# A change to a kernel

A Trainium2 kernel in raw Bass. Each change is traced through the code before it is run; then its result is given, and at the end why.

## The inputs

From the reference program:

~~~python
D_MODEL = 1024
BATCH = 1
SEQ = 512
DEPTH = 2
DEC_BATCH = 8
DEC_SEQ = 1
PAST_LEN = 2048
PAGE_SIZE = 128
N_EVEN = (DEPTH + 1) // 2
N_ODD = DEPTH // 2
MIX_WIDTH = D_MODEL
CONV_CH = MIX_WIDTH // 2
CONV_WIDTH = 31
NSA_HEADS = 8
NSA_KV_HEADS = 2
NSA_GROUP = NSA_HEADS // NSA_KV_HEADS
NSA_HD = (MIX_WIDTH - CONV_CH) // NSA_HEADS
CMP_BLOCK = 32
SEL_BLOCK = 64
SEL_RATIO = SEL_BLOCK // CMP_BLOCK
TOP_N = 16
WINDOW = 512
Q_BLOCK = 128
FORCE_SCORE = 1.0e4
NUM_BUCKETS = 32
MAX_DISTANCE = 1024
MLSTM_HEADS = 4
MLSTM_DK = D_MODEL // MLSTM_HEADS
MLSTM_DV = D_MODEL // MLSTM_HEADS
MLSTM_CHUNK = 64
MEM_TOKENS = 256
X_HEADS = 4
X_HD = D_MODEL // X_HEADS
D_FF = 2816
N_EXPERTS = 8
TOP_K = 2
D_FF_EXPERT = D_FF // TOP_K
RMS_EPS = 1e-6
LN_EPS = 1e-5
NEG = -1e30
IN_EVEN = 2 * CONV_CH + NSA_HEADS * NSA_HD + 6 * NSA_KV_HEADS * NSA_HD + 3 * NSA_HEADS
IN_ODD = 2 * MLSTM_HEADS * MLSTM_DK + 2 * MLSTM_HEADS * MLSTM_DV + 2 * MLSTM_HEADS
~~~

The reference program's inputs, by name, type and shape:

~~~text
x_prompt: float32 [1, 512, 1024]
x_sample: float32 [8, 1, 1024]
mem_prompt: float32 [1, 256, 1024]
cache_conv: float32 [1, 8, 30, 512]
cache_nsa_pages: float32 [1, 160, 128, 4, 2, 64]
cache_nsa_window: float32 [1, 8, 512, 2, 2, 64]
state_mlstm_c: float32 [1, 8, 4, 256, 256]
state_mlstm_n: float32 [1, 8, 4, 256]
state_mlstm_m: float32 [1, 8, 4]
cache_mem_kv: float32 [2, 8, 256, 2, 4, 256]
page_table: int32 [8, 16]
rel_bias: float32 [32, 8]
norm_mix: float32 [2, 1024]
norm_xattn: float32 [2, 1024]
norm_mem: float32 [2, 1024]
norm_ffn: float32 [2, 1024]
norm_final: float32 [1024]
w_in_even: float32 [1, 1024, 2328]
w_out_even: float32 [1, 1024, 1024]
conv_w: float32 [1, 31, 512]
conv_b: float32 [1, 512]
conv_ln_g: float32 [1, 512]
conv_ln_b: float32 [1, 512]
nsa_cmp_pe: float32 [1, 2, 32, 64]
nsa_cmp_w: float32 [1, 2, 32, 64, 64]
w_in_odd: float32 [1, 1024, 4104]
mlstm_b_i: float32 [1, 4]
mlstm_b_f: float32 [1, 4]
mlstm_norm: float32 [1, 1024]
w_out_odd: float32 [1, 1024, 1024]
xattn_wq: float32 [2, 1024, 1024]
xattn_wkv: float32 [2, 1024, 2048]
xattn_wo: float32 [2, 1024, 1024]
ffn_w_gu: float32 [1, 1024, 5632]
ffn_w_dn: float32 [1, 2816, 1024]
router_w: float32 [1, 1024, 8]
router_b: float32 [1, 8]
expert_w_gu: float32 [1, 8, 1024, 2816]
expert_w_dn: float32 [1, 8, 1408, 1024]
~~~

## The kernel

This version passes the check below. Parts that the changes do not touch are left out, as marked.

~~~python
import math
from contextlib import ExitStack
import numpy as np
import concourse.bass as bass
from concourse import mybir
F32 = mybir.dt.float32
BF16 = mybir.dt.bfloat16
F16 = mybir.dt.float16
I32 = mybir.dt.int32
U32 = mybir.dt.uint32
ALU = mybir.AluOpType
ACT = mybir.ActivationFunctionType
AX = mybir.AxisListType.X
P = 128
D = 1024
# ... lines 16 to 18 left out
T = S + NB
HT = T // 2
# ... lines 21 to 27 left out
CONV_W = 31
# ... lines 29 to 33 left out
NE = 8
# ... lines 35 to 42 left out
RING = 4
PARTS = 3
WSCALE = 64.0
# ... lines 46 to 90 left out
def body(nc, I, O, ctx):
# ... lines 92 to 94 left out
    def sem(name):
        if name not in sems:
            sems[name] = ctx.enter_context(nc.semaphore(name))
        return sems[name]
# ... lines 99 to 115 left out
    router = sb("router_w", [P, DC, NE])
# ... lines 117 to 130 left out
    def at(lo, *shape, rows=P):
        n = int(np.prod(shape))
        assert lo + n <= arena_words, (lo, n)
        v = arena[0:rows, lo:lo + n]
# ... lines 135 to 139 left out
    def parts_at(lo, kc, n=T):
        return at(lo, kc * n).bitcast(BF16).rearrange("p (t k n) -> p t k n", t=2, k=kc)
# ... lines 142 to 149 left out
    GL = at(0, CONV_C, GLW)
# ... lines 151 to 156 left out
    CA = at(22224, CONV_C, T)
# ... lines 158 to 225 left out
    ident_h = at(24420, 64).bitcast(F16)
    ident_b = at(24484, 64).bitcast(BF16)
    before = at(24548, 64).bitcast(BF16)
# ... lines 229 to 232 left out
    def eslot(s):
        if s < 2:
            return ring[:, s, :]
        return H[:, :, :, :].rearrange("p a b c -> p (a b c)").bitcast(F32)[:, 0:SLOT] if s == 2 else at(15360, SLOT)
    def eparts(i):
        return parts[:, i] if i < 2 else at(19456, SLOT).bitcast(BF16).rearrange("p (t n) -> p t n", t=2)
# ... lines 239 to 277 left out
    def weights(tag, src, chunks, kc, per):
        for c in range(0, chunks, per):
            n = min(per, chunks - c)
            parted.append(len(stream))
            stream.append((tag, [(lambda s, n=n: slot_view(s, n, kc * P),
                                  src[c:c + n].rearrange("c p n -> p c n"), None)]))
# ... lines 284 to 341 left out
    for n in parted:
        src = stream[n][1][0][1]
        words.append(PAGES * 2 * P if src is None else src.shape[1] * src.shape[2])
# ... lines 345 to 347 left out
        landed.append(total[n % SLOTS])
    const_loads = [(ident, I["c_ident"]), (vec, I["vectors"]), (group, I["c_group"]), (groupT, I["c_groupT"]),
                   (own, I["c_own"]), (rowok, I["c_row"]), (tri, I["c_tri"]), (experts_iota, I["c_expert"]),
                   (relx, I["relx"]), (rb, I["router_b"]), (gate_b, I["gate_b"]), (route, I["c_route"])]
    eunits = [("gu", 0, 0)]
    for b in range(BLOCKS):
        eunits += [("gu", b, c) for c in range(1, 6)]
        eunits += [("gu", b + 1, 0)] if b + 1 < BLOCKS else []
        eunits += [("dn", b, d) for d in range(4)]
    def tiles_of(i):
        kind, b, c = eunits[i]
        return 2 if kind == "dn" or c == 5 else 4
    def words_of(i):
        return tiles_of(i) * (DC if eunits[i][0] == "gu" else EXP_C) * P
    def pairs_of(c):
        return 1 if c == 5 else 2
    def turned_after(i):
        kind, b, c = eunits[i]
        if kind == "dn":
            return []
        if c == 0:
            return [(b - 1, 5)] if b else []
        return [(b, c - 1)] + ([(b, 5)] if c == 5 and b == BLOCKS - 1 else [])
    def rows_after(i):
        kind, b, c = eunits[i]
        return (b + 1, c - 3) if kind == "gu" and c in (3, 4) and b + 1 < BLOCKS else None
    STEPS = QB * 8
    def step(i):
        return i // 8, i // 4 % 2, i // 2 % 2, i % 2
    block = ctx.enter_context(nc.Block())
    def col(name, c=0, rows=P):
        return vec[0:rows, VEC[name] + c:VEC[name] + c + 1]
    def halves(unit):
        return unit[:, :].rearrange("p (a b) -> p a b", a=2)[:, :, 0:HT]
    def split(v):
        return v.rearrange("p (a b) -> p a b", a=2)
    @block.sync
    def _(sp):
        sp.dma_start(pages[:, :], I["page_table"]).then_inc(sem("pages_in"), 16)
        sp.wait_ge(sem("pages_in"), 16)
        for n, (tag, moves) in enumerate(stream):
            s = n % SLOTS
            if n >= SLOTS:
                sp.wait_ge(sem(f"slot_free{s}"), n // SLOTS)
            for dst, src, page in moves[::queues[n]]:
                if page is not None:
                    entry, lo, w = page
                    number = sp.value_load(pages[0:1, entry:entry + 1], min_val=0, max_val=I["pages"].shape[0] - 1)
                    src = I["pages"][bass.ds(number, 1), :, lo:lo + w].rearrange("a p n -> p (a n)")
                sp.dma_start(dst(s), src).then_inc(sem(f"slot_ready{s}"), 16)
        chosen = {}
# ... lines 399 to 405 stand in the diff
                sp.wait_ge(sem("h_over"), 1)
            else:
                sp.wait_ge(sem("hf_turned"), 1)
            if b >= NE and b not in chosen:
                if b == NE:
                    sp.wait_ge(sem("expert_ids"), 1)
# ... lines 412 to 422 stand in the diff
        stores = [0]
        def load(dst, src, name):
            pool.dma_start(dst, src).then_inc(sem(name), 16)
        def store(dst, src):
            stores[0] += 16
            pool.dma_start(dst, src).then_inc(sem("stored"), 16)
        def stored():
            pool.wait_ge(sem("stored"), stores[0])
        load(X[:, :, :], I["xT"], "x_in")
        for dst, src in const_loads:
            load(dst[:, :], src, "consts_in")
        load(pick[:, :, :], I["c_pick"].rearrange("p (a b) -> p a b", a=4), "consts_in")
        load(router[:, :, :], I["router_w"], "consts_in")
        load(PE_T, I["cmp_pe"], "cmp_pe_in")
        for c in range(CONV_C):
            load(GL[:, c, GLP:GLW].rearrange("p (b w) -> p b w", b=NB)[:, :, 0:CONV_W - 1], I["cache_conv"][:, c], "conv_in")
        load(TOH, I["c_toep"], "toep_in")
        pool.wait_ge(sem("glu_done"), due("glu_done", CONV_C))
        store(O["conv_p"], GL[:, :, S:GLP])
        for c in range(CONV_C):
            store(O["conv_s"][:, c], GL[:, c, GLP:GLW].rearrange("p (b w) -> p b w", b=NB)[:, :, 1:CONV_W])
        pool.wait_ge(sem("kv_done"), due("kv_done"))
        store(O["kv"], KV[:, :, :])
        store(O["win_k_s"][:, :, 0:S - 1], I["win_k"][:, :, 1:S])
        store(O["win_v_s"][:, 0:S - 1, :], I["win_v"][:, 1:S, :])
        with nc.allow_non_contiguous_dma(reason="one new column per sample"):
            store(O["win_k_s"][:, :, S - 1:S].rearrange("b p n -> p b n"), KV[:, 4, S:T].rearrange("p (b n) -> p b n", n=1))
            store(O["win_v_s"][:, S - 1:S, :].rearrange("b n p -> p b n"), KV[:, 5, S:T].rearrange("p (b n) -> p b n", n=1))
        for h in range(8):
            pool.wait_ge(sem("toep_row"), due("toep_row"))
            store(toep_dram[h, 0:P * 641].rearrange("(p n) -> p n", p=P)[:, 0:640], TSP)
            stored()
            pool.sem_inc(sem("toep_row_out"), 1)
        for h in range(8):
            load(E[:, h, :], toep_dram[h, 127:127 + P * 640].rearrange("(p n) -> p n", p=P)[:, 0:S], "toep_back")
        pool.wait_ge(sem("attention_over"), due("attention_over"))
        load(OHP, I["c_past"], "past_in")
        pool.wait_ge(sem("gates_tok"), due("gates_tok"))
        store(gates_dram.rearrange("(b n) -> b n", b=NB), small[0:NB, 0:24])
        stored()
        load(SG[:, 0:3], gates_dram.rearrange("(r n) -> r n", n=3), "gates_rows")
        pool.wait_ge(sem("pages_in"), 16)
        for n in shared_pool:
            s = n % SLOTS
            pool.wait_ge(sem(f"slot_free{s}"), n // SLOTS)
            for dst, _, (entry, lo, w) in stream[n][1][2::queues[n]]:
                number = pool.value_load(pages[0:1, entry:entry + 1], min_val=0, max_val=I["pages"].shape[0] - 1)
                pool.dma_start(dst(s), I["pages"][bass.ds(number, 1), :, lo:lo + w].rearrange("a p n -> p (a n)")).then_inc(sem(f"pages_pool{s}"), 16)
        for l in range(2):
            pool.wait_ge(sem("mixer_over"), due("mixer_over"))
            load(MX, I["memT"], "mem_in")
# ... lines 474 to 504 left out
        for g in range(TBN):
            for i in range(2):
                pool.indirect_dma_start(rows_dram[:, :], bass.IndirectOffsetOnAxis(SLOT_OF[0:TB, i, g:g + 1].bitcast(U32), 0),
# ... lines 508 to 522 left out
        for g in range(TBN):
            for i in range(2):
                pool.indirect_dma_start(GOT[:, g, i, :], None, outs_dram[:, :],
                                        bass.IndirectOffsetOnAxis(SLOT_OF[0:TB, i, g:g + 1].bitcast(U32), 0)).then_inc(sem(f"gathered{g}"), 16)
# ... lines 527 to 530 left out
    def _(pe):
# ... lines 532 to 540 left out
        def over_features(rhs, kc, who, n=T):
            pe.wait_ge(sem(f"{who}_unit_free"), due(f"{who}_unit_free"))
            u = take_unit[who]()
            for a in range(2):
                lo, w = (a * HT, HT) if n == T else (a * n // 2, n // 2)
                for k in range(kc):
                    ins = mm(u[:, a * 512:a * 512 + w], ones[:, :], rhs[:, k, lo:lo + w], start=(k == 0), stop=(k == kc - 1))
# ... lines 548 to 560 left out
        def project(src, chunks, kc, per, readers, n=T, cols=P, wait_chunks=None):
            w = n // 2 if n == T else n
            for c in range(chunks):
# ... lines 564 to 569 left out
                for a in range(n // w):
                    for k in range(kc):
                        if wait_chunks and c == 0 and a == 0:
                            pe.wait_ge(sem(wait_chunks), due(wait_chunks))
                        for i, j in ((0, 0), (0, 1), (1, 0)):
                            weight, x = wt[:, i, c % per, k, 0:cols], src[:, j, k, a * w:a * w + w]
                            ins = mm(u[0:cols, a * 512:a * 512 + w], weight if i else weight.bitcast(F16), x.bitcast(F16) if j else x,
# ... lines 577 to 588 left out
        def compress(u, columns, values):
            for v in range(2):
                for j in range(CMP):
                    for i, x in ((0, 0), (0, 1), (1, 0)):
                        weight, value = CW[:, v, i, j, :], values(x, v, j)
                        ins = mm(u[:, columns(v)], weight if i else weight.bitcast(F16), value if x else value.bitcast(F16),
# ... lines 595 to 599 left out
        compress(u, lambda v: slice(v, v + 1), lambda x, v, j: PEP[:, x, v, j:j + 1]).then_inc(sem("vector_unit_ready"), 1)
# ... lines 601 to 603 left out
        compress(u, lambda v: slice(v * 16, v * 16 + 16), lambda x, v, j: KVP[:, x, v, j:S:CMP]).then_inc(sem("vector_unit_ready"), 1)
        for b in range(NB):
# ... lines 606 to 610 left out
            compress(u, lambda v: slice(v * 64, v * 64 + 64), lambda x, v, j: pg[:, x, :, v, :, j]).then_inc(sem("vector_unit_ready"), 1)
# ... lines 612 to 614 left out
        for h in range(8):
            pe.wait_ge(sem("scalar_unit_free"), due("scalar_unit_free"))
            u = take_unit["scalar"]()
            for a, (lo, w) in enumerate(((0, 512), (512, 128))):
                ins = mm(u[:, lo:lo + w], relx[:, h:h + 1].broadcast_to([33, P]), TOH[:, lo:lo + w],
# ... lines 620 to 793 left out
        for b in range(NB):
            r = slice(8 * b, 8 * b + 8)
# ... lines 796 to 805 left out
        def cross(l):
# ... lines 807 to 872 left out
            for b in range(NB):
# ... lines 874 to 877 left out
                for t in range(2):
                    for lo in (0, 512):
                        ins = mm(u[0:32, lo:lo + 512], XST[:, 2 * b + t, :], mv[:, b % 2, t, lo:lo + 512],
# ... lines 881 to 902 left out
        for h in range(NH):
# ... lines 904 to 912 left out
            for src in (HK, HV):
                pe.wait_ge(sem("scalar_unit_free"), due("scalar_unit_free"))
                u = take_unit["scalar"]()
                for g in range(QB):
                    for c in range(2):
                        ins = nc.tensor.transpose(u[:, g * 256 + c * P:g * 256 + (c + 1) * P], src[:, c, g * P:(g + 1) * P], ident[:, :])
# ... lines 919 to 954 left out
            for src in (HK, HQ):
                for half in range(2):
                    pe.wait_ge(sem("vector_unit_free"), due("vector_unit_free"))
                    u = take_unit["vector"]()
                    for b in range(4):
                        for c in range(2):
                            ins = mm(u[:, b * 256 + c * P:b * 256 + (c + 1) * P],
                                     src[:, c, S + half * 4 + b:S + half * 4 + b + 1].broadcast_to([P, P]), ident[:, :], start=True, stop=True)
# ... lines 963 to 997 left out
        for g in range(TBN):
            ins = mm(u[:, 512:520], ones_b[0:TB, :], BOTH[0:TB, g, :], start=(g == 0), stop=(g == TBN - 1))
        ins.then_inc(sem("vector_unit_ready"), 1)
        pe.wait_ge(sem("vector_unit_free"), due("vector_unit_free", 0) + UNITS)
        pe.wait_ge(sem("scalar_unit_free"), due("scalar_unit_free", 0) + UNITS)
        fills, xt_full, ht_full = [0], {}, {}
        def gate_bank(g):
            return psum_v[g // 2 % 2][:, g % 2 * 512:g % 2 * 512 + 512]
        def next_fill():
            f = fills[0]
            fills[0] += 1
            if f >= 2:
                pe.wait_ge(sem("turn_free"), f - 1)
            return psum_s[0][:, f % 2 * 512:f % 2 * 512 + 512]
        def turn_rows(b, part):
            if part == 0:
                pe.wait_ge(sem(f"rows_in{b % 3}"), 16 * (b // 3 + 1))
            row = XR[:, b % 3, :].bitcast(BF16)
            for half in range(2):
                bank = next_fill()
                for k in range(4):
                    lo = part * D + (4 * half + k) * P
                    data = row[:, lo:lo + P]
                    ins = mm(bank[:, k * P:(k + 1) * P], data if part else data.bitcast(F16), ident_b[:, :] if part else ident_h[:, :],
                             start=True, stop=True)
                ins.then_inc(sem("turned"), 1)
            xt_full[b] = fills[0]
            if part:
                pe.wait_ge(sem("turned"), fills[0])
                pe.sem_inc(sem("rows_turned"), 1)
        def turn_hidden(b, c):
            pe.wait_ge(sem("hidden_parts"), 6 * b + c + 1)
            bank, n = next_fill(), pairs_of(c)
            for part in range(2):
                for j in range(n):
                    data = HIDP[c % 2][:, part, j * P:(j + 1) * P]
                    ins = mm(bank[:, (part * n + j) * P:(part * n + j + 1) * P], data if part else data.bitcast(F16),
                             ident_b[:, :] if part else ident_h[:, :], start=True, stop=True)
            ins.then_inc(sem("turned"), 1)
            ht_full[b] = fills[0]
        turn_rows(0, 0)
        turn_rows(0, 1)
        for i, (kind, b, c) in enumerate(eunits):
            n, kc = tiles_of(i), DC if kind == "gu" else EXP_C
            if c == 0:
                pe.wait_ge(sem("turn_free"), xt_full[b] if kind == "gu" else ht_full[b])
            if kind == "gu":
                if 6 * b + c >= 4:
                    pe.wait_ge(sem("gate_free"), 6 * b + c - 3)
                data, bank = XT[b % 2], gate_bank(6 * b + c)[:, 0:n * P]
            else:
# ... lines 1049 to 1055 stand in the diff
                    stay, move = data[:, x, k, :], wt[:, w, :, k, :]
                    ins = mm(bank, stay if x else stay.bitcast(F16), move.bitcast(F16) if w else move,
                             start=(k == 0 and x + w == 0), stop=(k == kc - 1 and x == 1))
            ins.then_inc(sem("e_done"), 1)
            for at_b, at_c in turned_after(i):
                turn_hidden(at_b, at_c)
            if rows_after(i):
                turn_rows(*rows_after(i))
        for g in range(TBN):
            pe.wait_ge(sem("y_token"), g + 1)
            pe.wait_ge(sem("vector_unit_free"), due("vector_unit_free"))
            u = take_unit["vector"]()
            for k in range(DC):
                ins = nc.tensor.transpose(u[:, k * P:k * P + TB], GOT[:, g, 0, k * P:(k + 1) * P], ident[0:TB, 0:TB])
            ins.then_inc(sem("vector_unit_ready"), 1)
        norm()
    @block.scalar
    def _(act):
        due, sent = counter(), counter()
        next_unit = turns(psum_s)
        act.sem_inc(sem("scalar_unit_free"), UNITS)
        sent("scalar_unit_free", UNITS)
        A = nc.scalar.activation
        loaded = [0]
        def load_pages():
            n = shared_scalar[loaded[0]]
            loaded[0] += 1
            s = n % SLOTS
            act.wait_ge(sem(f"slot_free{s}"), n // SLOTS)
            for dst, _, (entry, lo, w) in stream[n][1][1::queues[n]]:
                number = act.value_load(pages[0:1, entry:entry + 1], min_val=0, max_val=I["pages"].shape[0] - 1)
                act.dma_start(dst(s), I["pages"][bass.ds(number, 1), :, lo:lo + w].rearrange("a p n -> p (a n)")).then_inc(sem(f"slot_ready{s}"), 16)
        def squares(src, n=T, kc=DC):
            for k in range(kc):
                if k >= 2:
                    act.wait_ge(sem("square_used"), due("square_used"))
                A(sq[:, k % 2, 0:n], src[:, k, 0:n], ACT.Square).then_inc(sem("square"), 1)
                act.wait_ge(sem("square"), sent("square"))
            act.wait_ge(sem("square_used"), due("square_used"))
        def norm(src, dst=H, n=T, tmp=None):
            squares(src, n)
            act.wait_ge(sem("mean_copied"), due("mean_copied"))
            A(inv[:, 0:n], inv[:, 0:n], ACT.Sqrt).then_inc(sem("root"), 1)
            act.wait_ge(sem("root"), sent("root"))
            if dst is not None:
                for k in range(DC):
                    act.wait_ge(sem("scaled"), due("scaled"))
                    from_ = sq[:, k % 2, 0:n] if tmp is None else tmp[:, k, 0:n]
                    A(dst[:, 0, k, 0:n], from_, ACT.Copy).then_inc(sem("high"), 1)
                    act.wait_ge(sem("high"), sent("high"))
        act.wait_ge(sem("x_in"), 16)
# ... lines 1107 to 1109 left out
        for c in range(CONV_C):
# ... lines 1111 to 1114 left out
            A(tmp, ev, ACT.Copy).then_inc(sem("scalar_unit_free"), 1)
# ... lines 1116 to 1123 left out
        for c in range(4):
            act.wait_ge(sem("scalar_unit_ready"), due("scalar_unit_ready"))
            u = next_unit()
            A(split(Q[:, c, :]), halves(u), ACT.Copy, scale=0.125).then_inc(sem("scalar_unit_free"), 1)
# ... lines 1128 to 1135 left out
        for h in range(8):
# ... lines 1137 to 1140 left out
            A(TSP[:, 0:320], u[:, 0:320], ACT.Copy).then_inc(sem("scalar_steps"), 1)
            act.wait_ge(sem("scalar_steps"), sent("scalar_steps"))
            A(TSP[:, 320:640], u[:, 320:640], ACT.Copy).then_inc(sem("scalar_unit_free"), 1)
# ... lines 1144 to 1147 left out
        A(VTOK.rearrange("p a b c -> p (a b c)"), u[:, :], ACT.Copy).then_inc(sem("scalar_unit_free"), 1)
# ... lines 1149 to 1151 left out
        A(small[0:NB, 0:24], u[0:NB, 96:120], ACT.Copy).then_inc(sem("scalar_steps"), 1)
        act.wait_ge(sem("scalar_steps"), sent("scalar_steps"))
        act.sem_inc(sem("gates_tok"), 1)
        A(GTOK.rearrange("p a b -> p (a b)"), u[:, 0:96], ACT.Copy).then_inc(sem("scalar_steps"), 1)
        act.wait_ge(sem("scalar_steps"), sent("scalar_steps"))
        A(VC, u[0:16, 128:256], ACT.Copy).then_inc(sem("scalar_steps"), 1)
        act.wait_ge(sem("scalar_steps"), sent("scalar_steps"))
        A(NEWV.rearrange("p a b -> p (a b)"), u[0:NB, 256:512], ACT.Copy).then_inc(sem("scalar_steps"), 1)
        act.wait_ge(sem("scalar_steps"), sent("scalar_steps"))
        A(VCS.rearrange("p a b -> p (a b)"), u[:, 512:1024], ACT.Copy).then_inc(sem("scalar_unit_free"), 1)
# ... lines 1162 to 1177 left out
        def read_compressed(qb):
# ... lines 1179 to 1181 left out
            A(CPT[0:wc, :, :].rearrange("p a b -> p (a b)"), u[0:wc, :], ACT.Copy).then_inc(sem("scalar_unit_free"), 1)
# ... lines 1183 to 1194 left out
        for i in range(STEPS):
# ... lines 1196 to 1198 left out
            A(PT[:, 0:qb + 1, :, :].rearrange("p a b c -> p (a b c)"), u[:, 0:2 * (qb + 1) * P], ACT.Copy).then_inc(sem("scalar_unit_free"), 1)
# ... lines 1200 to 1212 left out
        A(SW[:, 0:S], u[0:64, 0:S], ACT.Copy).then_inc(sem("scalar_steps"), 1)
        act.wait_ge(sem("scalar_steps"), sent("scalar_steps"))
        A(SW[:, S:S + 1], u[0:64, S + 1:S + 2], ACT.Copy).then_inc(sem("scalar_steps"), 1)
        act.wait_ge(sem("scalar_steps"), sent("scalar_steps"))
        A(SS[:, PAST:PAST + 1], u[0:64, S:S + 1], ACT.Copy).then_inc(sem("scalar_unit_free"), 1)
# ... lines 1218 to 1230 left out
        A(SPT.rearrange("p a b -> p (a b)"), u[:, :], ACT.Copy).then_inc(sem("scalar_unit_free"), 1)
# ... lines 1232 to 1234 left out
        A(WPT.rearrange("p a b -> p (a b)"), u[:, 0:256], ACT.Copy).then_inc(sem("scalar_steps"), 1)
        act.wait_ge(sem("scalar_steps"), sent("scalar_steps"))
        A(CPT2, u[:, 256:320], ACT.Copy).then_inc(sem("scalar_steps"), 1)
        act.wait_ge(sem("scalar_steps"), sent("scalar_steps"))
        A(NEWT.rearrange("p a b -> p (a b)"), u[0:8, 320:448], ACT.Copy).then_inc(sem("scalar_unit_free"), 1)
# ... lines 1240 to 1243 left out
        def cross(l):
            act.wait_ge(sem("mem_in"), 16 * (l + 1))
            norm(MX, MH, MEM)
            for c in range(16):
                act.wait_ge(sem("scalar_unit_ready"), due("scalar_unit_ready"))
                u = next_unit()
                A(MK[:, c, :], u[:, 0:MEM], ACT.Copy).then_inc(sem("scalar_unit_free"), 1)
# ... lines 1251 to 1253 left out
            for c in range(DC):
                act.wait_ge(sem("scalar_unit_ready"), due("scalar_unit_ready"))
                u = next_unit()
                A(split(QX[:, c, :]), halves(u), ACT.Copy, scale=0.0625).then_inc(sem("scalar_unit_free"), 1)
                act.wait_ge(sem("scalar_unit_free"), sent("scalar_unit_free"))
            act.sem_inc(sem("qx_ready"), 1)
            for t in range(2):
                act.wait_ge(sem("scalar_unit_ready"), due("scalar_unit_ready"))
                u = next_unit()
                A(MV[:, t, :], u[:, :], ACT.Copy).then_inc(sem("scalar_unit_free"), 1)
# ... lines 1264 to 1275 left out
            for qb in range(QB):
# ... lines 1277 to 1280 left out
                A(XPT.rearrange("p a b -> p (a b)"), u[:, :], ACT.Copy).then_inc(sem("scalar_unit_free"), 1)
# ... lines 1282 to 1311 left out
        A(FM[0:4, 2, :], FM[0:4, 2, :], ACT.Exp, scale=-1.0).then_inc(sem("gate_value"), 1)
# ... lines 1313 to 1317 left out
        A(FM[0:4, 5, 0:S], FM[0:4, 4, 0:S], ACT.Exp, scale=-1.0).then_inc(sem("gate_value"), 1)
        act.wait_ge(sem("gate_value"), sent("gate_value"))
        for h in range(NH):
            if h:
                act.wait_ge(sem("head_over"), due("head_over"))
            for i, dst in enumerate((HQ, HK, HV, HO)):
                for c in range(2):
                    act.wait_ge(sem("scalar_unit_ready"), due("scalar_unit_ready"))
                    u = next_unit()
                    fn, sc_ = (ACT.Sigmoid, 1.0) if i == 3 else (ACT.Copy, 0.0625 if i == 1 else 1.0)
                    A(split(dst[:, c, :]), halves(u), fn, scale=sc_).then_inc(sem("scalar_unit_free"), 1)
                    act.wait_ge(sem("scalar_unit_free"), sent("scalar_unit_free"))
            if h == 0:
                act.wait_ge(sem("scalar_unit_ready"), due("scalar_unit_ready"))
                u = next_unit()
                A(GC.rearrange("p a b -> p (a b)"), u[:, 0:16], ACT.Copy).then_inc(sem("scalar_unit_free"), 1)
                act.wait_ge(sem("scalar_unit_free"), sent("scalar_unit_free"))
                act.sem_inc(sem("gc_ready"), 1)
            act.sem_inc(sem("head_ready"), 1)
            for dst in (KTOK, VTK):
                act.wait_ge(sem("scalar_unit_ready"), due("scalar_unit_ready"))
                u = next_unit()
                A(dst.rearrange("p a b -> p (a b)"), u[:, :], ACT.Copy).then_inc(sem("scalar_unit_free"), 1)
                act.wait_ge(sem("scalar_unit_free"), sent("scalar_unit_free"))
            act.sem_inc(sem("tok_head"), 1)
            for sb_ in range(QB):
                w = S - sb_ * P
                act.wait_ge(sem("w_arg"), due("w_arg"))
                A(WRAW[:, 0:w], WRAW[:, 0:w], ACT.Exp).then_inc(sem("w_exp"), 1)
                act.wait_ge(sem("w_exp"), sent("w_exp"))
            act.wait_ge(sem("w_arg"), due("w_arg"))
            A(SM[:, 0:4], SM[:, 0:4], ACT.Exp).then_inc(sem("w_exp"), 1)
            act.wait_ge(sem("w_exp"), sent("w_exp"))
            act.wait_ge(sem("w_arg"), due("w_arg"))
            A(SM[:, 8:32], SM[:, 8:32], ACT.Exp).then_inc(sem("w_exp"), 1)
            act.wait_ge(sem("w_exp"), sent("w_exp"))
            act.wait_ge(sem("c_in"), 16 * (h + 1))
            for c in range(2 * NB):
                A(CS[:, c, :], CS[:, c, :], ACT.Copy, scale=SM[:, 8 + c % NB:9 + c % NB]).then_inc(sem("c_decayed"), 1)
            act.wait_ge(sem("scalar_unit_ready"), due("scalar_unit_ready"))
            u = next_unit()
            if h:
                act.wait_ge(sem("c_prompt_out"), due("c_prompt_out"))
            A(NP_[:, h, :], u[:, 512:514], ACT.Copy).then_inc(sem("scalar_steps"), 1)
            act.wait_ge(sem("scalar_steps"), sent("scalar_steps"))
            for vc in range(2):
                ins = A(CO[:, vc, :], u[:, vc * 256:(vc + 1) * 256], ACT.Copy)
                if vc:
                    ins.then_inc(sem("scalar_unit_free"), 1)
                    act.wait_ge(sem("scalar_unit_free"), sent("scalar_unit_free"))
                else:
                    ins.then_inc(sem("scalar_steps"), 1)
                    act.wait_ge(sem("scalar_steps"), sent("scalar_steps"))
                act.sem_inc(sem("c_prompt_done"), 1)
            act.wait_ge(sem("head_h"), due("head_h"))
            A(sq[:, 0, :], HH[:, 0, :], ACT.Square).then_inc(sem("scalar_steps"), 1)
            act.wait_ge(sem("scalar_steps"), sent("scalar_steps"))
            A(sq[:, 1, :], HH[:, 1, :], ACT.Square).then_inc(sem("head_out"), 1)
            act.wait_ge(sem("head_out"), sent("head_out"))
            act.wait_ge(sem("mean_copied"), due("mean_copied"))
            A(inv[:, :], inv[:, :], ACT.Sqrt).then_inc(sem("root"), 1)
            act.wait_ge(sem("root"), sent("root"))
        act.wait_ge(sem("residual"), due("residual"))
# ... lines 1381 to 1395 stand in the diff
            act.wait_ge(sem("scalar_unit_ready"), due("scalar_unit_ready"))
            u = next_unit()
            A(TOK[:, g, :], u[0:TB, :], ACT.Copy).then_inc(sem("scalar_unit_free"), 1)
            act.wait_ge(sem("scalar_unit_free"), sent("scalar_unit_free"))
            act.sem_inc(sem("token_rows"), 1)
        act.wait_ge(sem("router_max"), due("router_max"))
        A(LOG[0:TB, :, 0], LOG[0:TB, :, 0], ACT.Exp).then_inc(sem("router_exp"), 1)
        act.wait_ge(sem("router_exp"), sent("router_exp"))
        fills = [0]
        def gate_bank(g):
            return psum_v[g // 2 % 2][:, g % 2 * 512:g % 2 * 512 + 512]
        def full_bank():
            f = fills[0]
            fills[0] += 1
            act.wait_ge(sem("turned"), f + 1)
            return psum_s[0][:, f % 2 * 512:f % 2 * 512 + 512]
        def read_rows(b, part):
            for half in range(2):
                bank = full_bank()
                dst = XT[b % 2][:, part, 4 * half:4 * half + 4, :].rearrange("p k m -> p (k m)")
                A(dst if part else dst.bitcast(F16), bank, ACT.Copy).then_inc(sem("turn_free"), 1)
        def read_hidden(b, c):
            bank, n = full_bank(), pairs_of(c)
            for part in range(2):
                dst = HIDT[:, part, 2 * c:2 * c + n, :].rearrange("p k m -> p (k m)")
                ins = A(dst if part else dst.bitcast(F16), bank[:, part * n * P:(part + 1) * n * P], ACT.Copy)
            ins.then_inc(sem("turn_free"), 1)
        read_rows(0, 0)
        read_rows(0, 1)
        for i, (kind, b, c) in enumerate(eunits):
            if i == 0:
                high_part(2)
            elif i + PARTS - 1 < len(eunits):
                high_part(i + PARTS - 1)
            if kind == "gu":
                g, n = 6 * b + c, pairs_of(c)
                act.wait_ge(sem("e_done"), i + 1)
                if g >= 2:
                    act.wait_ge(sem("gate_free"), g - 1)
                gates = gate_bank(g)[:, 0:n * 2 * P].rearrange("p (j t m) -> p j t m", j=n, t=2)[:, :, 0, :]
                A(SIL[:, g % 2, 0:n * P].rearrange("p (j m) -> p j m", j=n), gates, ACT.Silu, scale=1.0 / WSCALE).then_inc(sem("silu_done"), 1)
            for at_b, at_c in turned_after(i):
                read_hidden(at_b, at_c)
            if rows_after(i):
                read_rows(*rows_after(i))
            if kind == "dn" and c == 3:
                act.wait_ge(sem("e_done"), i + 1)
                if b >= 2:
                    act.wait_ge(sem(f"out_stored{b % 2}"), 16 * (b // 2))
                A(OUTR[:, b % 2, :], psum_s[1][:, :], ACT.Copy, scale=1.0 / WSCALE).then_inc(sem("out_ready"), 1)
# ... lines 1446 to 1448 left out
    def _(dve):
# ... lines 1450 to 1453 left out
        V = nc.vector
        splits = [0]
        def split_weights():
# ... lines 1457 to 1461 left out
            high, low = parts[:, m % 2, 0, 0:n].bitcast(F16), parts[:, m % 2, 1, 0:n]
# ... lines 1463 to 1467 left out
            V.tensor_tensor(low, ring[:, s, 0:n], high, ALU.subtract).then_inc(sem("parts_ready"), 1)
            dve.wait_ge(sem("parts_ready"), sent("parts_ready"))
            dve.sem_inc(sem(f"slot_free{s}"), 1)
        def split_into(high, low, value):
            V.tensor_scalar(high, value, 65504.0, -65504.0, ALU.min, ALU.max).then_inc(sem("vector_steps"), 1)
            dve.wait_ge(sem("vector_steps"), sent("vector_steps"))
            V.tensor_tensor(low, value, high, ALU.subtract).then_inc(sem("vector_steps"), 1)
            dve.wait_ge(sem("vector_steps"), sent("vector_steps"))
        def split_compression(v):
# ... lines 1477 to 1479 left out
            split_into(CW[:, v, 0].bitcast(F16), CW[:, v, 1], slot_view(s, CMP, P))
            dve.sem_inc(sem(f"slot_free{s}"), 1)
        def in_parts(dst, k, value):
            V.tensor_copy(dst[:, 0, k], value).then_inc(sem("vector_steps"), 1)
            dve.wait_ge(sem("vector_steps"), sent("vector_steps"))
            V.tensor_tensor(dst[:, 1, k].bitcast(F16), value, dst[:, 0, k], ALU.subtract).then_inc(sem("vector_steps"), 1)
# ... lines 1486 to 1488 left out
        def norm(src, dst, gain, n=T, bias=1e-6, tmp=None):
# ... lines 1490 to 1501 left out
            for k in range(DC + 1):
                if k < DC:
                    V.scalar_tensor_tensor(scaled(k), src[:, k, 0:n], col(gain, k), inv[:, 0:n], ALU.mult, ALU.mult).then_inc(sem("vector_steps"), 1)
                    dve.wait_ge(sem("vector_steps"), sent("vector_steps"))
                    dve.sem_inc(sem("scaled"), 1)
                if k:
                    dve.wait_ge(sem("high"), due("high"))
                    V.tensor_tensor(dst[:, 1, k - 1, 0:n].bitcast(F16), scaled(k - 1), dst[:, 0, k - 1, 0:n], ALU.subtract).then_inc(sem("normed"), 1)
# ... lines 1510 to 1519 left out
        def convolve(c, first, end):
            for j in range(first, end):
                wj, dst, src = col("conv_w", c * CONV_W + j), CA[:, c, 0:S], GL[:, c, j:j + S]
                if j == 0:
                    V.tensor_scalar(dst, src, wj, col("conv_b", c), ALU.mult, ALU.add).then_inc(sem("vector_steps"), 1)
                    dve.wait_ge(sem("vector_steps"), sent("vector_steps"))
                else:
                    V.scalar_tensor_tensor(dst, src, wj, dst, ALU.mult, ALU.add).then_inc(sem("vector_steps"), 1)
# ... lines 1528 to 1545 left out
        V.tensor_tensor(before[:, :], tri[:, :], ident[:, :], ALU.subtract).then_inc(sem("vector_steps"), 1)
# ... lines 1547 to 1573 left out
        split_into(PEP[:, 0].bitcast(F16), PEP[:, 1], PE_T)
        dve.sem_inc(sem("cmp_w_ready"), 1)
        split_into(KVP[:, 0].bitcast(F16), KVP[:, 1], KV[:, 0:2, 0:S])
# ... lines 1577 to 1613 left out
        for c in range(CONV_C):
            V.tensor_tensor(CA[:, c, :], CA[:, c, :], inv[:, :], ALU.subtract).then_inc(sem("vector_steps"), 1)
# ... lines 1616 to 1634 left out
        in_parts(H, slice(0, 4), CA)
        dve.wait_ge(sem("toep_back"), 16 * 8)
        dve.wait_ge(sem("tok_ready"), due("tok_ready"))
        def shift_compressed(qb):
# ... lines 1639 to 1652 left out
            V.tensor_tensor(CP[:, :, 0:wc], CP[:, :, 0:wc], small[:, 32:40].rearrange("p (a b) -> p a b", b=1).broadcast_to([P, 8, wc]), ALU.subtract).then_inc(sem("cmp_shifted"), 1)
# ... lines 1654 to 1726 left out
        V.tensor_scalar(SCM[:, 0, :], u[0:64, 0:64], small[0:64, 78:79], None, ALU.subtract).then_inc(sem("vector_unit_free"), 1)
# ... lines 1728 to 1791 left out
        for k in range(2):
            dst = CA[64 * k:64 * k + 64, :, S:T].rearrange("p g b -> p b g")
            got = [u[64 * k:64 * k + 64, lo:lo + 64].rearrange("p (b k g) -> p b k g", k=2, g=4)[:, :, k, :] for lo in (0, 512)]
# ... lines 1795 to 1803 left out
        in_parts(H, slice(4, 8), CA)
# ... lines 1805 to 1807 left out
        def cross(l):
# ... lines 1809 to 1824 left out
            for qb in range(QB):
# ... lines 1826 to 1838 left out
                V.tensor_tensor(AO[:, 1, :, qb * P:(qb + 1) * P].bitcast(F16), got, AO[:, 0, :, qb * P:(qb + 1) * P], ALU.subtract).then_inc(sem("vector_unit_free"), 1)
# ... lines 1840 to 1881 left out
            for h in range(4):
# ... lines 1883 to 1885 left out
                ins = V.tensor_tensor(AO[:, 1, 2 * h:2 * h + 2, S:T].bitcast(F16), got, AO[:, 0, 2 * h:2 * h + 2, S:T], ALU.subtract)
# ... lines 1887 to 1927 left out
        V.tensor_tensor(e_, e_, x_, ALU.subtract).then_inc(sem("vector_steps"), 1)
# ... lines 1929 to 1938 left out
        V.tensor_tensor(lf, lf, l_, ALU.subtract).then_inc(sem("vector_steps"), 1)
# ... lines 1940 to 1944 left out
        V.tensor_tensor(e_[:, 0:S], ig[:, 0:S], l_[:, 0:S], ALU.subtract).then_inc(sem("vector_steps"), 1)
# ... lines 1946 to 1956 left out
        for h in range(NH):
# ... lines 1958 to 1969 left out
            for sb_ in range(QB):
                w = S - sb_ * P
                V.tensor_scalar(WRAW[:, 0:w], MB[:, sb_ * P:S], GC[:, sb_, h:h + 1], -1.0, ALU.subtract, ALU.mult).then_inc(sem("vector_steps"), 1)
# ... lines 1973 to 1984 left out
            V.tensor_scalar(SM[:, 0:4], GC[:, :, h], MB[:, S - 1:S], None, ALU.subtract).then_inc(sem("vector_steps"), 1)
# ... lines 1986 to 1999 left out
            V.tensor_tensor(SM[:, 8:16], inter, mt, ALU.subtract).then_inc(sem("vector_steps"), 1)
            dve.wait_ge(sem("vector_steps"), sent("vector_steps"))
            V.tensor_tensor(SM[:, 16:24], gi, mt, ALU.subtract).then_inc(sem("vector_steps"), 1)
# ... lines 2003 to 2034 left out
            for half in range(2):
                dve.wait_ge(sem("vector_unit_ready"), due("vector_unit_ready"))
                u = next_unit()
                if half == 0:
                    dve.wait_ge(sem("c_decayed"), due("c_decayed", 2 * NB))
                for b in range(4):
                    for vc in range(2):
                        bb = half * 4 + b
# ... lines 2043 to 2051 left out
            for half in range(2):
# ... lines 2053 to 2055 left out
                for vc in range(2):
                    lo = half * 4
                    ins = V.tensor_tensor(product, CS[:, vc * NB + lo:vc * NB + lo + 4, :], u[:, :].rearrange("p (a b) -> p a b", a=4), ALU.mult)
# ... lines 2059 to 2064 left out
                    V.tensor_reduce(HH[:, vc, S + lo:S + lo + 4], product, AX, ALU.add).then_inc(sem("vector_steps"), 1)
# ... lines 2066 to 2139 left out
        V.tensor_tensor(LOG[0:TB, :, 0], TOP8[0:TB, :, 1], TOP8[0:TB, :, 0], ALU.subtract).then_inc(sem("vector_steps"), 1)
        step_done()
        dve.sem_inc(sem("router_max"), 1)
        def token_parts(g):
            dve.wait_ge(sem("token_rows"), due("token_rows"))
            high, low = XTOK[:, g, 0:512].bitcast(F16), XTOK[:, g, 512:1024].bitcast(BF16)
            V.tensor_scalar(high, TOK[:, g, :], 65504.0, -65504.0, ALU.min, ALU.max).then_inc(sem("vector_steps"), 1)
            step_done()
            V.tensor_tensor(low, TOK[:, g, :], high, ALU.subtract).then_inc(sem("vector_steps"), 1)
# ... lines 2149 to 2151 left out
        dve.wait_ge(sem("vector_unit_ready"), due("vector_unit_ready"))
        u = next_unit()
        rank = u[0:TB, 0:TBN * 8].rearrange("p (g e) -> p g e", g=TBN)
        count = u[:, 512:520]
        V.tensor_tensor(MORE, count.rearrange("p (a e) -> p a e", a=1).broadcast_to([P, 4, 8]),
                        route[:, 8:40].rearrange("p (j e) -> p j e", j=4), ALU.is_gt).then_inc(sem("vector_steps"), 1)
        step_done()
        V.tensor_reduce(OVER, MORE.rearrange("p j e -> p e j"), AX, ALU.add).then_inc(sem("vector_steps"), 1)
        step_done()
        V.memset(ZERO8, 0.0).then_inc(sem("vector_steps"), 1)
        step_done()
        V.tensor_tensor_scan(CUM, OVER, ZERO8, 0.0, ALU.add, ALU.add).then_inc(sem("vector_steps"), 1)
        step_done()
        V.tensor_tensor(PAST_J, route[:, 40:104].rearrange("p (j e) -> p j e", j=8),
                        CUM.rearrange("p (a e) -> p a e", a=1).broadcast_to([P, 8, 8]), ALU.is_ge).then_inc(sem("vector_steps"), 1)
        step_done()
        V.tensor_reduce(EIDF, PAST_J, AX, ALU.add).then_inc(sem("vector_steps"), 1)
        step_done()
        V.tensor_scalar(expert_ids[:, :], EIDF[0:1, :], NE - 1.0, None, ALU.min).then_inc(sem("vector_steps"), 1)
        step_done()
        dve.sem_inc(sem("expert_ids"), 1)
        V.tensor_tensor(FAR, CUM, OVER, ALU.subtract).then_inc(sem("vector_steps"), 1)
        step_done()
        V.tensor_scalar(FAR, FAR, 128.0, 1024.0 - 128.0, ALU.mult, ALU.add).then_inc(sem("vector_steps"), 1)
        step_done()
        V.tensor_tensor(FAR, FAR, route[:, 0:8], ALU.subtract).then_inc(sem("vector_steps"), 1)
        step_done()
        V.scalar_tensor_tensor(PLACE[0:TB], rank, 128.0, FAR[0:TB].rearrange("p (a e) -> p a e", a=1).broadcast_to([TB, TBN, 8]),
                               ALU.is_ge, ALU.mult).then_inc(sem("vector_steps"), 1)
        step_done()
        V.tensor_tensor(PLACE[0:TB], PLACE[0:TB], rank, ALU.add).then_inc(sem("vector_unit_free"), 1)
        dve.wait_ge(sem("vector_unit_free"), sent("vector_unit_free"))
        V.tensor_tensor(PLACE[0:TB], PLACE[0:TB], route[0:TB, 0:8].rearrange("p (a e) -> p a e", a=1).broadcast_to([TB, TBN, 8]),
                        ALU.add).then_inc(sem("vector_steps"), 1)
        step_done()
        for i in range(2):
            V.tensor_tensor(PICKED[0:TB, i], HOT[0:TB, i], PLACE[0:TB], ALU.mult).then_inc(sem("vector_steps"), 1)
            step_done()
        V.tensor_reduce(SLOTF[0:TB], PICKED[0:TB], AX, ALU.add).then_inc(sem("vector_steps"), 1)
        step_done()
        V.tensor_copy(SLOT_OF[0:TB], SLOTF[0:TB]).then_inc(sem("vector_steps"), 1)
        step_done()
        for g in range(2, TBN):
            token_parts(g)
        dve.sem_inc(sem("slots_ready"), 1)
        dve.wait_ge(sem("router_exp"), due("router_exp"))
        V.tensor_scalar(LOG[0:TB, :, 1], LOG[0:TB, :, 0], 1.0, None, ALU.add).then_inc(sem("vector_steps"), 1)
        step_done()
        V.reciprocal(LOG[0:TB, :, 1], LOG[0:TB, :, 1]).then_inc(sem("vector_steps"), 1)
        step_done()
# ... lines 2202 to 2210 stand in the diff
                fills[0] += 1
                fill_of[6 * at_b + at_c] = fills[0]
            if rows_after(i):
                fills[0] += 2
        low_part(0)
        low_part(1)
        for i, (kind, b, c) in enumerate(eunits):
            if i + PARTS - 1 < len(eunits):
                low_part(i + PARTS - 1)
            if kind == "gu":
                g, n = 6 * b + c, pairs_of(c)
                ups = psum_v[g // 2 % 2][:, g % 2 * 512:g % 2 * 512 + n * 2 * P].rearrange("p (j t m) -> p j t m", j=n, t=2)[:, :, 1, :]
                dve.wait_ge(sem("silu_done"), g + 1)
                if g:
                    dve.wait_ge(sem("hidden_parts"), g)
                V.scalar_tensor_tensor(HB[:, 0:n * P].rearrange("p (j m) -> p j m", j=n), ups, 1.0 / WSCALE,
                                       SIL[:, g % 2, 0:n * P].rearrange("p (j m) -> p j m", j=n), ALU.mult, ALU.mult).then_inc(sem("gate_free"), 1)
                dve.wait_ge(sem("gate_free"), g + 1)
                if g >= 2:
                    dve.wait_ge(sem("turned"), fill_of[g - 2])
                high = HIDP[c % 2][:, 0, 0:n * P].bitcast(F16)
                V.tensor_scalar(high, HB[:, 0:n * P], 65504.0, -65504.0, ALU.min, ALU.max).then_inc(sem("vector_steps"), 1)
                step_done()
                V.tensor_tensor(HIDP[c % 2][:, 1, 0:n * P], HB[:, 0:n * P], high, ALU.subtract).then_inc(sem("hidden_parts"), 1)
        for g in range(TBN):
            dve.wait_ge(sem(f"gathered{g}"), 32)
            V.tensor_scalar(GOT[:, g, 0, :], GOT[:, g, 0, :], LOG[0:TB, g, 1:2], None, ALU.mult).then_inc(sem("vector_steps"), 1)
            step_done()
            V.scalar_tensor_tensor(GOT[:, g, 0, :], GOT[:, g, 1, :], LOG[0:TB, g, 2:3], GOT[:, g, 0, :], ALU.mult, ALU.add).then_inc(sem("y_token"), 1)
        for g in range(TBN):
            dve.wait_ge(sem("vector_unit_ready"), due("vector_unit_ready"))
            u = next_unit()
            own_x = X[:, :, g * TB:(g + 1) * TB]
            V.tensor_tensor(own_x, own_x, u[:, :].rearrange("p (k m) -> p k m", k=DC)[:, :, 0:TB], ALU.add).then_inc(sem("vector_unit_free"), 1)
            dve.wait_ge(sem("vector_unit_free"), sent("vector_unit_free"))
        dve.sem_inc(sem("residual"), 1)
        dve.wait_ge(sem("vector_unit_ready"), due("vector_unit_ready"))
        u = next_unit()
        V.tensor_scalar(split(inv[:, :]), halves(u), 1.0 / D, 1e-6, ALU.mult, ALU.add).then_inc(sem("vector_unit_free"), 1)
        dve.wait_ge(sem("vector_unit_free"), sent("vector_unit_free"))
        dve.sem_inc(sem("mean_copied"), 1)
        dve.wait_ge(sem("root"), due("root"))
        V.reciprocal(inv[:, :], inv[:, :]).then_inc(sem("vector_steps"), 1)
        dve.wait_ge(sem("vector_steps"), sent("vector_steps"))
        for k in range(DC):
            V.scalar_tensor_tensor(X[:, k, :], X[:, k, :], col("final", k), inv[:, :], ALU.mult, ALU.mult).then_inc(sem("vector_steps"), 1)
            dve.wait_ge(sem("vector_steps"), sent("vector_steps"))
        dve.sem_inc(sem("y_done"), 1)
OUTS = {
    "y": (P, DC, T), "conv_p": (P, CONV_C, CONV_W - 1), "conv_s": (P, CONV_C, NB, CONV_W - 1), "kv": (P, 6, T),
# ... lines 2261 to 2263 left out
def kernel(**inputs):
# ... lines 2265 to 2267 left out
    A = np.ascontiguousarray
# ... lines 2269 to 2322 left out
    g["router_w"] = A(a["router_w"][0].reshape(DC, P, NE).transpose(1, 0, 2))
    g["router_b"] = A(np.broadcast_to(a["router_b"][0], (P, NE)))
# ... lines 2325 to 2373 left out
    return tuple(A(v) for v in (y[:S].reshape(1, S, D), y[S:].reshape(NB, 1, D), conv_p, conv_s, nsa_p, nsa_s,
                                win_p, win_s, c_p, c_s, n_p, n_s, m_p, m_s, mkv))
~~~

## The check

Each version is built for the chip and then run in the instruction-level simulator with its race detector on. The run must end, and the outputs must be finite and agree with the reference within bounds. A version can fail by a data race, a semaphore race, a deadlock, NaN or inf, wrong values, a read of memory that it has not written, or a refusal by the build. The simulator fills memory that was never written with NaN and refuses most reads of bytes that still belong to an earlier tile.

## Change 1, to the kernel above

~~~diff
--- before.py
+++ after.py
@@ -399,7 +399,7 @@
         for m, (kind, b, c) in enumerate(eunits):
             s = m % RING
             if m >= RING:
-                sp.wait_ge(sem("e_low"), m - RING + 1)
+                sp.wait_ge(sem("e_low"), 2 * (m - RING + 1))
             elif s < 2:
                 sp.wait_ge(sem(f"slot_free{s}"), len(range(s, len(stream), SLOTS)))
             elif s == 2:
@@ -412,11 +412,13 @@
                 chosen[b] = sp.value_load(expert_ids[0:1, b - NE:b - NE + 1], min_val=0, max_val=NE - 1)
             n = tiles_of(m)
             table, first = (I["expert_w_gu"], 4 * c) if kind == "gu" else (I["expert_w_dn"], 2 * c)
-            if b < NE:
-                src = table[b, first:first + n].rearrange("c p n -> p c n")
-            else:
-                src = table[bass.ds(chosen[b], 1), first:first + n].rearrange("a c p n -> p (a c) n")
-            sp.dma_start(eslot(s)[:, 0:words_of(m)].rearrange("p (c n) -> p c n", c=n), src).then_inc(sem(f"e_in{s}"), 16)
+            half, into = n // 2, eslot(s)[:, 0:words_of(m)].rearrange("p (c n) -> p c n", c=n)
+            for lo in (0, half):
+                if b < NE:
+                    src = table[b, first + lo:first + lo + half].rearrange("c p n -> p c n")
+                else:
+                    src = table[bass.ds(chosen[b], 1), first + lo:first + lo + half].rearrange("a c p n -> p (a c) n")
+                sp.dma_start(into[:, lo:lo + half], src).then_inc(sem(f"e_in{s}" if lo else f"e_first{s}"), 16)
     @block.gpsimd
     def _(pool):
         due = counter()
@@ -1049,7 +1051,7 @@
                 if c == 0 and b:
                     pe.wait_ge(sem("out_ready"), b)
                 data, bank = HIDT, psum_s[1][:, c * 256:(c + 1) * 256]
-            pe.wait_ge(sem("e_low"), i + 1)
+            pe.wait_ge(sem("e_low"), 2 * i + 2)
             wt = eparts(i % PARTS)[:, :, 0:words_of(i)].rearrange("p t (c k m) -> p t c k m", c=n, k=kc)
             for k in range(kc):
                 for x, w in ((0, 0), (0, 1), (1, 0)):
@@ -1381,15 +1383,16 @@
         cross(1)
         def high_part(m):
             s = m % RING
-            act.wait_ge(sem(f"e_in{s}"), 16 * (m // RING + 1))
             if m >= PARTS:
                 act.wait_ge(sem("e_done"), m - PARTS + 1)
             elif m < 2:
                 act.wait_ge(sem("parts_free"), len(parted))
             else:
                 act.wait_ge(sem("hf_turned"), 1)
-            n = words_of(m)
-            A(eparts(m % PARTS)[:, 0, 0:n], eslot(s)[:, 0:n], ACT.Copy, scale=WSCALE).then_inc(sem("e_high"), 1)
+            n = words_of(m) // 2
+            for i in range(2):
+                act.wait_ge(sem(f"e_in{s}" if i else f"e_first{s}"), 16 * (m // RING + 1))
+                A(eparts(m % PARTS)[:, 0, i * n:(i + 1) * n], eslot(s)[:, i * n:(i + 1) * n], ACT.Copy, scale=WSCALE).then_inc(sem("e_high"), 1)
         high_part(0)
         high_part(1)
         for g in range(TBN):
@@ -2202,9 +2205,11 @@
         V.tensor_tensor(LOG[0:TB, :, 2], LOG[0:TB, :, 0], LOG[0:TB, :, 1], ALU.mult).then_inc(sem("vector_steps"), 1)
         step_done()
         def low_part(m):
-            dve.wait_ge(sem("e_high"), m + 1)
-            n, half = words_of(m), eparts(m % PARTS)
-            V.scalar_tensor_tensor(half[:, 1, 0:n].bitcast(F16), eslot(m % RING)[:, 0:n], WSCALE, half[:, 0, 0:n], ALU.mult, ALU.subtract).then_inc(sem("e_low"), 1)
+            n, half = words_of(m) // 2, eparts(m % PARTS)
+            for i in range(2):
+                dve.wait_ge(sem("e_high"), 2 * m + i + 1)
+                words_ = slice(i * n, (i + 1) * n)
+                V.scalar_tensor_tensor(half[:, 1, words_].bitcast(F16), eslot(m % RING)[:, words_], WSCALE, half[:, 0, words_], ALU.mult, ALU.subtract).then_inc(sem("e_low"), 1)
         fills, fill_of = [4], {}
         for i in range(len(eunits)):
             for at_b, at_c in turned_after(i):
~~~

### Trace

1. The hunks in order.
- SP: the reuse wait on `e_low` becomes `2 * (m - RING + 1)`.
- SP: one load per unit becomes two, of `half` tiles each. The first posts to the new `e_first{s}`, the second to `e_in{s}`.
- PE: the wait on `e_low` becomes `2 * i + 2`.
- ACT `high_part`: the `e_in` wait moves below the other waits and splits. Two Copies of `words_of(m) // 2` words each raise `e_high`.
- DVE `low_part`: two waits on `e_high`, and two `scalar_tensor_tensor` that each raise `e_low`.
- Buffers touched are `eslot(s)` and `eparts`. No PSUM bank changes hands.

2. Sizes of the halves. `words_of` is `tiles_of(i) * (DC if ... else EXP_C) * P`. DC is 1024/128 = 8, and D_FF_EXPERT = 1408 makes EXP_C 11.
- A gu unit with c < 5 has 4 tiles of 1024 words: 4096 words, half = 2, n = 2048.
- A gu unit with c = 5 has 2 tiles: 2048 words, half = 1, n = 1024.
- A dn unit has 2 tiles of 1408 words: 2816 words, half = 1, n = 1408.

All tile counts are even, so no tile is dropped. `into[:, lo:lo+half]` with lo = 0 covers words 0 to n-1, and with lo = half covers n to 2n-1. These are the spans that `eslot(s)[:, i * n:(i + 1) * n]` reads. The halves meet exactly.

3. Shapes and indices of the loads. In a fixed block, `table[b, first + lo:first + lo + half]` becomes `p c n` of [128, half, words per tile], which equals the destination slice. For c = 5, first = 20 and lo is 0 or 1, so tiles 20 and 21 are read, the same pair that `first:first + 2` named. For dn with c = 3, first = 6, giving tiles 6 and 7. In a chosen block, `a c p n -> p (a c) n` with a = 1 gives half in the middle, also when half is 1. `for lo in (0, half)` never gives lo = 0 twice, since half is at least 1; `if lo` picks `e_first` for the first piece and `e_in` for the second. The partition stays in dim 0 of the SBUF side. Bounds and shapes hold.

4. Can an early completion of one load stand in for the other? The Trainium skill's DMA page says a DMA posts +16 from engines that finish independently, and that two DMAs in flight on one semaphore can satisfy a wait early. Here the two pieces of a unit count on different semaphores. For round 0, `e_first0` reaches 16 only from piece 0 of m = 0. Round 1 is m = 4, which SP issues only after `e_low >= 2 * (4 - 4 + 1)` = 2. That needs both DVE pieces of unit 0, the second of which waits `e_high >= 2`, the second Copy of unit 0, which came after ACT's wait on `e_in0 >= 16`; the first Copy came after `e_first0 >= 16`. So each counter is full and waited upon before a new increment can begin. At m = 9, s = 1, ACT waits for 16 * 3 = 48 on each, and m = 5 and m = 1 were consumed earlier by the same chain. Each count has one meaning.

5. Does SP overwrite a slot too early? At m = 4 the wait is 2, at m = 5 it is 4, and at the last M it is 2(M - 3), which counts units 0 through M-4 in full. DVE raises `e_low` twice per unit in program order, and its queue is strict FIFO by the skill. The chain through `e_high` covers ACT's reads as well. A value of 2(m-3) cannot be reached with the second half of unit m-4 outstanding. Slots 2 and 3 keep their `h_over` and `hf_turned` branches.

6. ACT against DMA inside one slot: the first Copy may run while piece 1 is still landing. It reads words 0 to n-1, while the DMA writes n to 2n-1 on every partition. The bytes are disjoint. For the second Copy, `e_in{s}` at 16 * (m // RING + 1) proves piece 1 landed, and the second Copy reads only piece 1. That resolves the split of the waits.

7. Counts of `e_high`. `high_part(0)` makes 1 and 2, `high_part(1)` 3 and 4, `high_part(2)` at i = 0 makes 5 and 6. DVE's `low_part(0)` waits 1 then 2, `low_part(1)` 3 then 4, and `low_part(2)` 5 then 6. At i = 10, both sides handle m = 12: DVE waits 25 and 26, and ACT brings the total there. Two neighbouring Copies on ACT increment without a wait on the first one's increment between; they write disjoint words, and one FIFO engine orders the increments, so 2m+1 can only mean piece 0 of unit m. Numbers agree on every trip.

8. PE's read of `eparts`. At i = 0 it waits for 2, at i = 10 for 22, at the last L for 2L + 2. That is both low halves of unit i, each following its high half through `e_high`. The matmuls read all `words_of(i)` words, and both halves are written. The reverse hazard: for m = 3, parts slot 0, ACT waits `e_done >= 1`, so unit 0's matmuls are finished before the first Copy; DVE's low writes follow through `e_high >= 7`. The `e_done` wait stands above the loop and so guards both Copies.

9. Moved wait and deadlock. `high_part(0)` now waits `parts_free` before `e_first0`; SP's load of unit 0 waits for `slot_free`, not for ACT's Copy. For m = 2 both engines use `hf_turned`, raised independently of `high_part(2)` by its place before the expert loop on the printed lines; its raising line is left out. In steady state m = i + 2: ACT needs `e_done >= i`, the prior unit; SP needs `e_low >= 2(i - 1)`, units through i - 2; DVE needs ACT. PE at i needs `e_low` 2i + 2, issued two trips ahead. No cycle arises; the relation is the former one scaled by two.

10. Operand legality and names. Each Copy is SBUF fp32 to SBUF bf16, and the DVE operation takes an fp32 and a bf16 input from SBUF to an f16 view, offsets being multiples of the element size. In `low_part`, `half` is still the `eparts` view and `n` the half length; `words_` slices both alike. The loop's `i` is local to the helper functions, so the outer `i` of the expert loops is unharmed. `e_first0` to `e_first3` add four semaphores; the total is not formable from the printed lines. No printed wait on `e_high` or `e_low` was left at the old scale.

11. Weighing. The riskiest new access is the first Copy reading a slot while the second load lands. It is closed by the disjoint words and by `e_first{s}` counting only the first piece, with reuse closed by `2 * (m - RING + 1)`. No fault follows from the printed lines, so the forecast is that the version passes.

Verdict before the run: it passes the check (chance of passing: 93 in 100).

### Result

The version passed the check. It also gave the right result on a Trainium2 chip.

## Why change 1 passed

A near version failed with a semaphore race:

~~~text
SemaphoreRace: Activation (I-28295) waits for semaphore $105 e_in0 >= 16, which can be met by SP (I-2967) (incremented it to 16) and also by SP (I-2968) (incremented it to 32): on hardware the wait may pass after either.
~~~

From that version to this one:

~~~diff
--- before.py
+++ after.py
@@ -419,5 +419,5 @@
                 else:
                     src = table[bass.ds(chosen[b], 1), first + lo:first + lo + half].rearrange("a c p n -> p (a c) n")
-                sp.dma_start(into[:, lo:lo + half], src).then_inc(sem(f"e_in{s}"), 16)
+                sp.dma_start(into[:, lo:lo + half], src).then_inc(sem(f"e_in{s}" if lo else f"e_first{s}"), 16)
     @block.gpsimd
     def _(pool):
@@ -1392,5 +1392,5 @@
             n = words_of(m) // 2
             for i in range(2):
-                act.wait_ge(sem(f"e_in{s}"), 16 * (2 * (m // RING) + i + 1))
+                act.wait_ge(sem(f"e_in{s}" if i else f"e_first{s}"), 16 * (m // RING + 1))
                 A(eparts(m % PARTS)[:, 0, i * n:(i + 1) * n], eslot(s)[:, i * n:(i + 1) * n], ACT.Copy, scale=WSCALE).then_inc(sem("e_high"), 1)
         high_part(0)
~~~

The easiest place to break is the arrival of the two loads of one unit. SP issues them back to back into one slot with no wait between them, and ACT's first Copy needs only the first. The line that keeps this right is `.then_inc(sem(f"e_in{s}" if lo else f"e_first{s}"), 16)`, matched by `act.wait_ge(sem(f"e_in{s}" if i else f"e_first{s}"), 16 * (m // RING + 1))`: each counter has at most one load in flight.

The near version posted both loads to `e_in{s}` and waited `16 * (2 * (m // RING) + i + 1)`. For unit 0 that is 16 and then 32. The message names that wait, `e_in0 >= 16`, and two SP increments that can meet it. The rule is in the message and in the DMA skill page: DMAs need not complete in issue order, and two in flight on one semaphore can fill a count together. The first Copy could then read words still landing.

Between rounds, `sp.wait_ge(sem("e_low"), 2 * (m - RING + 1))` keeps the next load off the counter until both halves of the earlier unit have been consumed, which follows ACT's waits on both semaphores.

The trace in hindsight. The forecast was right. Step 4 decided it: separate counters, each waited upon before its next round; step 5 closed reuse and step 6 the disjoint words. Step 6 holds: the second Copy reads only piece 1, and `e_in{s}` counts only piece 1. Recounted: 4096, 2048 and 2816 words; `e_low` 2, 22 and 2L + 2; `e_high` 25 and 26 for m = 12; 48 at m = 9. Step 9 is false in "For m = 2 both engines use `hf_turned`": SP's load of unit 2 has `s == 2` and waits on `h_over`, and only ACT's `high_part(2)` waits on `hf_turned`; the change touches neither wait, so the forecast does not hang on it. Step 9 rested on the left-out line that raises `hf_turned`, and step 10 could not form the semaphore total; the run settles both doubts, as no deadlock or refusal came.

To carry over. When one load is split into two that are in flight together and a consumer starts after the first, check that each has its own semaphore and that the slot's reuse wait follows consumption of both halves.
